# A change to a kernel

A Trainium2 kernel in Tile. Each change is traced through the code before it is run; then its result is given, and at the end why.

## The inputs

From the reference program:

~~~python
D_MODEL = 1024
BATCH = 1
SEQ = 1024
DEPTH = 2
N_MIXERS = 2
RMS_EPS = 1e-6
ROPE_THETA = 10000.0
Q_BLOCK = 128
MAX_POS_OFFSET = 4096
DA_HEADS = 8
DA_QK_DIM = 64
DA_V_DIM = 2 * DA_QK_DIM
DA_WIDTH = DA_HEADS * DA_V_DIM
MLA_HEADS = 8
MLA_Q_LORA = 384
MLA_KV_LORA = 256
MLA_NOPE = 128
MLA_ROPE = 64
MLA_V = 128
MLA_WIDTH = MLA_HEADS * MLA_V
MLA_IN = MLA_Q_LORA + MLA_KV_LORA + MLA_ROPE + MLA_WIDTH
kernel_name = "hybrid_diffattn_mla_adaln_encoder"
_drawn_inputs = setup_inputs
def setup_inputs(seed: int = 0) -> dict:
    key = jax.random.key(seed)
    ks = jax.random.split(key, 24)
    f32 = jnp.float32
    nrm = lambda k, shape, fan_in: jax.random.normal(k, shape, f32) * (fan_in ** -0.5)
    gain = lambda k, n: 1.0 + 0.02 * jax.random.normal(k, (n,), f32)
    D = D_MODEL
    x = jax.random.normal(ks[0], (BATCH, SEQ, D), f32)
    c = jax.random.normal(ks[1], (BATCH, D), f32)
    offs = jax.random.randint(ks[2], (BATCH, 1), 0, MAX_POS_OFFSET, dtype=jnp.int32)
    positions = offs + jnp.arange(SEQ, dtype=jnp.int32)[None, :]
    return {
        "x": x,
        "c": c,
        "positions": positions,
        "ada_w0": nrm(ks[3], (D, 3 * D), D),
        "ada_b0": 0.02 * jax.random.normal(ks[4], (3 * D,), f32),
        "norm_g0": gain(ks[5], D),
        "w_in0": nrm(ks[6], (D, 4 * DA_WIDTH), D),
        "lam_q1": 0.1 * jax.random.normal(ks[7], (DA_QK_DIM,), f32),
        "lam_k1": 0.1 * jax.random.normal(ks[8], (DA_QK_DIM,), f32),
        "lam_q2": 0.1 * jax.random.normal(ks[9], (DA_QK_DIM,), f32),
        "lam_k2": 0.1 * jax.random.normal(ks[10], (DA_QK_DIM,), f32),
        "subln_g": gain(ks[11], DA_V_DIM),
        "w_out0": nrm(ks[12], (DA_WIDTH, D), DA_WIDTH),
        "ada_w1": nrm(ks[13], (D, 3 * D), D),
        "ada_b1": 0.02 * jax.random.normal(ks[14], (3 * D,), f32),
        "norm_g1": gain(ks[15], D),
        "w_in1": nrm(ks[16], (D, MLA_IN), D),
        "q_a_norm_g": gain(ks[17], MLA_Q_LORA),
        "w_q_b": nrm(ks[18], (MLA_Q_LORA, MLA_HEADS * (MLA_NOPE + MLA_ROPE)), MLA_Q_LORA),
        "kv_a_norm_g": gain(ks[19], MLA_KV_LORA),
        "w_kv_b": nrm(ks[20], (MLA_KV_LORA, MLA_HEADS * (MLA_NOPE + MLA_V)), MLA_KV_LORA),
        "w_out1": nrm(ks[21], (MLA_WIDTH, D), MLA_WIDTH),
        "final_norm_g": gain(ks[22], D),
    }
def setup_inputs(seed=0):
    import zlib
    import numpy as np
    out = dict(_drawn_inputs(seed))
    spreads = {}
    factors = {'ada_b0': 2.765,
     'norm_g0': 6.017,
     'lam_q1': 200.0,
     'lam_k1': 64.0,
     'lam_q2': 8.0,
     'lam_k2': 8.0,
     'subln_g': 6.983,
     'ada_b1': 4.924,
     'norm_g1': 8.0,
     'q_a_norm_g': 8.0,
     'kv_a_norm_g': 8.0,
     'final_norm_g': 19.962}
    for name, (base, spread) in spreads.items():
        noise = np.random.default_rng([zlib.crc32(name.encode()), seed]).standard_normal(out[name].shape)
        drawn = base * np.exp(spread * noise) if base else spread * noise
        out[name] = __import__('jax').numpy.asarray(drawn.astype(out[name].dtype))
    for name, factor in factors.items():
        out[name] = (out[name] * factor).astype(out[name].dtype)
    return out
~~~

## The kernel

This version passes the check below. Parts that the changes do not touch are left out, as marked.

~~~python
import math
from contextlib import ExitStack, nullcontext
import numpy as np
import concourse.bass as bass
import concourse.tile as tile
from concourse import mybir
from concourse._compat import with_exitstack
from concourse.masks import make_identity
F32 = mybir.dt.float32
F32R = mybir.dt.float32r
I32 = mybir.dt.int32
BF16 = mybir.dt.bfloat16
# ... lines 13 to 20 left out
NT = T // P
KT = D // P
HF = 512
NH = 8
QL = 384
KVL = 256
EPS = 1e-6
_W = [("norm_g0", KT), ("ada_bsh0", KT), ("ada_bsc0", KT), ("norm_g1", KT), ("ada_bsh1", KT),
      ("ada_bsc1", KT), ("subln_g", 1), ("q_a_norm_g", 3), ("kv_a_norm_g", 2), ("inv", 1), ("ada_bg0", KT), ("ada_bg1", KT)]
VEC, NVEC = {}, 0
for _n, _c in _W:
    VEC[_n] = (NVEC, _c)
    NVEC += _c
DEF = 7
ROT = 3
DEF1 = 0
FILL0 = ((1, 2, 1, 1, 1, 0), (1, 1, 1, 1, 1, 1)) * 3 + ((1, 2, 1, 1, 1, 0), (1, 1, 1, 1, 1, 0))
FILL1 = ((1, 0, 1, 0), (0, 1, 0, 0)) * 4
# ... lines 39 to 48 stand in the diff
FILL7 = ((0, 1, 2, 1, 1, 0),) + ((0, 1, 1, 1, 1, 0),) * 2
G_WAIT = 5
G1_AT = 7
VB = (3, 3)
WV1 = 3
ADA_B = 4
X1_AT = 6
HL_V = (0, 1)
SKEW1 = 3
X_ACT0 = (0, 2)
X_CUT = 256
WARM = (8, 9)
SIN_AT = (4, 5, 7)
FIN_LAG = 1
SKEW = 1
PADL = 96 // 4
PADR = 96 // 4
GUARD = 2.0 ** 40
# ... lines 67 to 70 left out
def f32v(ap):
    return ap.bitcast(F32)
@with_exitstack
def trunk(ctx: ExitStack, tc: tile.TileContext, A, out):
    nc = tc.nc
    SP, PE, V, S, G = nc.sync, nc.tensor, nc.vector, nc.scalar, nc.gpsimd
    def pool(stack, name, bufs=1, side="left", space=None):
        kw = dict(name=name, bufs=bufs, reuse_waits="tile")
        if space is not None:
            kw["space"] = space
            if space == DRAM:
                kw.pop("reuse_waits")
# ... lines 83 to 106 left out
                return psa.tile([P, HF], F32, name=name, tag="acc", bufs=2)
# ... lines 108 to 112 left out
    wst = pool(ctx, "wst", side="right")
# ... lines 114 to 132 left out
    for l in range(2):
        a_ = const.tile([P, KT], F32, name=f"moda{l}")
        b_ = const.tile([P, KT], F32, name=f"modb{l}")
        mods.append((part(f"norm_g{l}"), part(f"ada_bsh{l}"), part(f"ada_bsc{l}"), a_, b_))
# ... lines 137 to 144 left out
        G.tensor_tensor(out=y, in0=w, in1=mhalf[:, :n], op=ALU.pow)
# ... lines 146 to 153 left out
    def mm3(psum, ah, al, bh, bl, first, last, skip=False):
        PE.matmul(psum, ah, bh, start=first, stop=False, skip_group_check=skip)
        PE.matmul(psum, ah, bl, start=False, stop=False, skip_group_check=skip)
        mm3.last = PE.matmul(psum, al, bh, start=False, stop=last, skip_group_check=skip).ins
    mk = {}
    def behind(eng):
        return tc.issue_after(mk[eng]) if eng in mk else nullcontext()
    def in_turn(ins):
        return tc.keep_in_program_order(ins) if mk else ins
    def load_strip(srcs, nks, wp=None, pair_of=None):
        return split_strip(fetch_strip(srcs, nks), wp, pair_of)
    def fetch_strip(srcs, nks):
        raws = []
        for src, nk in zip(srcs, nks):
            raw = wst.tile([P, HF], F32, name="wraw", tag="wraw", bufs=2)
            fetch_strip.last = SP.dma_start(raw[:, : nk * P], src).ins
            raws.append((raw, nk))
        return raws
    def split_strip(raws, wp=None, pair_of=None):
        hi, lo = [], []
        for raw, nk in raws:
            h_, l_ = split_raw(raw, nk, wp, pair_of)
            hi += h_
            lo += l_
        return hi, lo
    def split_raw(raw, nk, wp=None, pair_of=None):
        hi, lo = [], []
        n = nk * P
        if pair_of:
            h_, l_ = pair_of()
        else:
            h_ = (wp or wst).tile([P, HF], F32R, name="wh", tag="whl", bufs=4 if wp else 6)
            l_ = (wp or wst).tile([P, HF], F32R, name="wl", tag="whl", bufs=4 if wp else 6)
        with behind("S"):
            cp = S.copy(h_[:, :n], raw[:, :n])
        sub = (V if pair_of else G).tensor_sub(l_[:, :n], raw[:, :n], f32v(h_[:, :n]))
        if not pair_of:
            in_turn(sub)
        for k in range(nk):
            hi.append(h_[:, k * P : (k + 1) * P])
            lo.append(l_[:, k * P : (k + 1) * P])
        load_strip.last = cp.ins
# ... lines 196 to 198 left out
        acc = bank("acc", "acc")
# ... lines 200 to 204 left out
    def gen_half(w, rhs, half, consume):
        hi, lo = w
        n = len(hi)
        for k in range(n):
            if k == 0:
                acc = bank("acc", "acc")
            rh, rl = rhs[k][half]
            mm3(acc, hi[k], lo[k], rh, rl, k == 0, k == n - 1)
            if k == n - 1:
                consume(acc)
            yield
    def gen_strips(items, ready):
        n = len(ready)
        raws = items[n][0]()
        for i, (_, rhs, consume) in enumerate(items):
# ... lines 220 to 222 left out
            for half in range(2):
                for k, _ in enumerate(gen_half(w, rhs, half, lambda acc, half=half, consume=consume: consume(acc, half))):
                    if half == 1 and k in at:
                        for a, b in zip(nxt, split_raw(*raws.pop(0))):
# ... lines 227 to 231 left out
    class Side:
# ... lines 233 to 236 left out
        def tick(self):
            if self.q:
                t = self.q.pop(0)
# ... lines 240 to 245 left out
    class Stream:
# ... lines 247 to 249 left out
        def step(self, n):
            for _ in range(n):
                if next(self.gen, self) is self:
# ... lines 253 to 255 left out
    def rope(rp, acc, half, scale, eng=G, add=V):
        cs = slice(half * HF, half * HF + HF)
        raw = rp.tile([P, HF], F32, name="rp_raw", tag="rp", bufs=6)
# ... lines 259 to 266 left out
        r_ = eng.tensor_mul(r, raw, cosT[:, cs])
        if eng is G:
# ... lines 269 to 273 left out
        def fin():
            if add is not G:
                with behind("V"):
                    V.tensor_add(r, r, sw)
            return r
        return rot, fin
# ... lines 280 to 294 left out
    def store_v(l, sp, acc, tt, fh, tag="vst", bufs=None):
        v = sp.tile([P, 2, HF], F32R, name="v_hl", tag=tag, bufs=bufs or VB[l])
        store_v.act = S.copy(v[:, 0, :], acc).ins
# ... lines 298 to 303 left out
    def load_v(vp, l, h):
        vt = []
        for th in range(2):
            t = vp.tile([P, 2, 4, P], F32R, name="vt", tag="vt", bufs=3)
            SP.dma_start(f32v(t), vS[l][h // 4][h % 4, th])
            vt.append(t)
        return vt
    def transpose_p(p, pth, ptl, t, kh):
        tr = bank("tr", "tr", [P, 4, P])
        for j in range(4):
            kt = kh * 4 + j
            transpose_p.last = PE.transpose(tr[:, j, :], p[:, kt * P : (kt + 1) * P], ident).ins
        dst = slice(t * P, (t + 1) * P)
        mk["S"] = S.copy(pth[kh][:, :, dst], tr).ins
        mk["V"] = V.tensor_sub(ptl[kh][:, :, dst], tr, f32v(pth[kh][:, :, dst])).ins
# ... lines 319 to 325 left out
    def softmax_part(ap_, s_ps, zs, bufs=3):
        nm = sm.tile([P, 1], F32, name="nm")
        mk["V"] = V.reduce_max(nm, s_ps, axis=AX.X, negate=True).ins
        e = ap_.tile([P, T], F32, name="e", tag="e", bufs=bufs) if ap_ else s_ps
        mk["S"] = S.activation(e, s_ps, AF.Exp, bias=nm, scale=1.0, accum_out=zs).ins
# ... lines 331 to 339 left out
    def mod_load(src, mp, nb, tag="ada"):
        w = mp.tile([P, D], F32, name="ada", tag=tag, bufs=nb)
        mod_load.last = SP.dma_start(w, src).ins
# ... lines 343 to 345 left out
    def mod_pair(l, j, ws, c_):
# ... lines 347 to 350 left out
        return V.scalar_tensor_tensor(out=a_[:, js], in0=a_[:, js], scalar=1.0, in1=g[:, js], op0=ALU.add, op1=ALU.mult).ins
    def gen_mods(load, c2):
        g, bsh, bsc, a_, b_ = mods[1]
        for j in range(KT):
            for i, (bias, acc) in enumerate(((bsh, b_), (bsc, a_))):
# ... lines 356 to 362 left out
    def norm_x(ss, xs, on_act=()):
        y = inv_rms(ss, len(xs))
        for j, x_ in enumerate(xs):
# ... lines 366 to 370 left out
    def h_chunk(l, xn4, k, dst, hp, sub=G, wide=False, act=False, f32=None):
        _, _, _, a_, b_ = mods[l]
# ... lines 373 to 383 left out
        h_chunk.act = S.activation(hh, tr[:, :n, :], AF.Identity, bias=bk, scale=ak).ins
        if act:
            h_chunk.act = S.activation(tmp, tr[:, :n, :], AF.Identity, bias=bk, scale=ak).ins
        else:
            V.tensor_scalar(tmp, tr[:, :n, :], ak, bk, op0=ALU.mult, op1=ALU.add)
        return sub.tensor_sub(hl, tmp, f32v(hh)).ins
    stH = ExitStack()
    Hp = pool(stH, "H", side="right")
    h0 = [[(Hp.tile([P, HF], F32R, name=f"h0h{k}_{f}"), Hp.tile([P, HF], F32R, name=f"h0l{k}_{f}")) for f in range(2)] for k in range(KT)]
# ... lines 393 to 398 left out
    pg = pool(stG, "pg")
    p1 = pool(st1, "p1a")
    def load_x(half, j):
# ... lines 402 to 405 left out
        for i, piece in enumerate(x_):
            n = D // len(x_)
            load_x.last = SP.dma_start(piece, A["x"][half * 4 + j, :, i * n : i * n + n]).ins
        return x_
    def sq_piece(piece, dst, on_act):
        n = piece.shape[1]
        if on_act:
            junk = p1.tile([P, D], BF16, name="junk", tag="junk", bufs=1)
            return S.activation(junk[:, :n], piece, AF.Square, accum_out=dst)
        junk = p1.tile([P, D], BF16, name="junk2", tag="h32", bufs=2)
        return V.tensor_tensor_reduce(out=junk[:, :n], in0=piece, in1=piece, scale=1.0, scalar=0.0, op0=ALU.mult, op1=ALU.add, accum_out=dst)
    def sq_halves(pieces, dst):
        other = sm.tile([P, 1], F32, name="xs2")
        sq_piece(pieces[0], dst, True)
        sq_piece(pieces[1], other, False)
        V.tensor_add(dst, dst, other)
    def fetch_wv(src):
        raw = p1b.tile([P, HF], F32, name="wvr", tag="wvr", bufs=2)
        SP.dma_start(raw, src)
        return raw
    def load_wv(src, eng=G):
        return split_wv(fetch_wv(src), eng)
    def split_wv(raw, eng=G):
# ... lines 429 to 435 stand in the diff
    def keep_busy(n):
        for _ in range(n):
            PE.matmul(warm[:, 0:P], ones, ones, start=True, stop=True)
    crow = p1.tile([P, D], F32, name="crow", tag="ada", bufs=ADA_B)
    th = p1.tile([P, D], F32, name="cth", tag="ada", bufs=ADA_B)
    SP.dma_start(crow[0:1, :], A["c"])
    xs0 = [load_x(0, 0)]
    xs0 += [load_x(0, j) for j in range(1, 4)]
    keep_busy(WARM[0])
    def ada0(j, i):
        return mod_load(A["ada_ss0"][j, i], p1, ADA_B)
    wm0 = [ada0(0, i) for i in range(2)]
    posi = p1.tile([P, 256], I32, name="posi", tag="rot", bufs=3)
    ang = p1.tile([P, 256], F32, name="ang", tag="rot", bufs=3)
    kk = p1.tile([P, 256], F32, name="kk", tag="rot", bufs=3)
    def angles():
        V.tensor_copy(ang, posi)
        V.tensor_scalar(ang, ang, inv[:, 0:1], None, op0=ALU.mult)
# ... lines 454 to 469 left out
    c_act = S.activation(th[0:1, :], crow[0:1, :], AF.Tanh, scale=0.5).ins
    c_last = V.scalar_tensor_tensor(out=crow[0:1, :], in0=th[0:1, :], scalar=1.0, in1=crow[0:1, :], op0=ALU.add, op1=ALU.mult).ins
    cb = bank("cb", "cb", [P, D])
    for f in range(2):
        fs = slice(f * HF, f * HF + HF)
        spread = PE.matmul(cb[:, fs], ones[0:1, :], crow[0:1, fs], start=True, stop=True).ins
    with tc.issue_after(spread):
# ... lines 477 to 480 left out
    for j in range(3):
        with tc.issue_after(c_act if j in X_ACT0 else c_last):
# ... lines 483 to 489 left out
    h_chunk.act = S.mul(xs0[3][0][:, :X_CUT], xs0[3][0][:, :X_CUT], y0[3]).ins
# ... lines 491 to 494 left out
    def sines(n):
        with tc.issue_after(h_chunk.act):
# ... lines 497 to 502 left out
        if n == 2:
            with tc.issue_after(m_last):
                V.tensor_mul(kk, kk, kk)
                V.tensor_scalar(kk, kk, -2.0, 1.0, op0=ALU.mult, op1=ALU.add)
            with tc.issue_after(x_last):
# ... lines 508 to 515 left out
    wv0, wk0 = [], [[], []]
    def ada_pair():
        t = p1.tile([P, 2, HF], F32R, name="wq0", tag="ada", bufs=ADA_B)
        return t[:, 0, :], t[:, 1, :]
    mod_home = [lambda src: mod_load(src, p1, ADA_B)]
    mods_g = gen_mods(lambda src: mod_home[0](src), c2)
    m_last = None
    for k in range(-1, KT + SKEW):
        if k + 1 < KT:
            wm = wm0 if k < 0 else [ada0(k + 1, i) for i in range(2)]
            vraw = fetch_wv(A["w_v0"][k + 1, 0])
            if k + 2 in (1, 4):
                with tc.issue_after(mod_load.last):
# ... lines 529 to 531 left out
            if k < 0:
                with tc.issue_after(h_chunk.act):
                    wv0.append(split_wv(vraw))
            with tc.issue_after(m_last) if m_last else nullcontext():
                m_last = mod_pair(0, k + 1, wm, cb)
            if k >= 0:
                with tc.issue_after(m_last):
                    next(angle_steps, None)
        if k < 0:
            with tc.issue_after(m_last):
                x_rest(0)
                x_rest(1)
        if k == 0:
            with tc.issue_after(m_last):
                x_rest(2)
                x_rest(3)
        if k == X1_AT:
            with tc.issue_after(mod_load.last):
                qraw = fetch_strip([A["w_s0"][0, 0, f] for f in range(2)], [4, 4])
            with tc.issue_after(fetch_strip.last):
                xs1 = [load_x(1, j) for j in range(4)]
            x_last = load_x.last
            with tc.issue_after(h_chunk.act):
                wq0 = split_strip(qraw, None, ada_pair)
            q_split = load_strip.last
        if 0 <= k < KT:
            h_chunk(0, xs0, k, h0[k][0], p1, act=True)
            if k % 4 == 0:
                with tc.issue_after(h_chunk.act):
                    for d_, w_ in zip(wk0, split_strip(kraw)):
                        d_ += w_
            if k + 1 < KT:
                with tc.issue_after(h_chunk.act):
                    wv0.append(split_wv(vraw))
# ... lines 566 to 569 left out
        k0, (wh, wl) = k - SKEW, wv0[k - SKEW]
        hh, hl = h0[k0][0]
        for tt in range(4):
            c_ = slice(tt * P, (tt + 1) * P)
            PE.matmul(vacc[tt], hh[:, c_], wh, start=k0 == 0, stop=False)
            PE.matmul(vacc[tt], hh[:, c_], wl, start=False, stop=False)
        PE.matmul(kacc, wk0[0][k0], hh, start=k0 == 0, stop=False)
        PE.matmul(kacc, wk0[1][k0], hh, start=False, stop=False)
        for tt in range(4):
            PE.matmul(vacc[tt], hl[:, tt * P : (tt + 1) * P], wh, start=False, stop=k0 == KT - 1)
        PE.matmul(kacc, wk0[0][k0], hl, start=False, stop=k0 == KT - 1)
    ssa, ssb = [sm.tile([P, 2], F32, name="xss") for _ in range(2)]
    with tc.issue_after(m_last):
        for j in range(2):
            sq_piece(xs1[j][0], ssa[:, j : j + 1], False)
    with tc.issue_after(h_chunk.act):
        for j in range(2):
            sx = sm.tile([P, 1], F32, name="xs2")
            sq_piece(xs1[2 + j][0], ssb[:, j : j + 1], True)
            sq_piece(xs1[2 + j][1], sx, True)
            V.tensor_add(ssb[:, j : j + 1], ssb[:, j : j + 1], sx)
    norm_x(ssa, xs1[:2])
    yb = inv_rms(ssb, 2)
    for j in range(2):
        V.tensor_scalar(xs1[2 + j][0], xs1[2 + j][0], yb[:, j : j + 1], None, op0=ALU.mult)
        S.mul(xs1[2 + j][1], xs1[2 + j][1], yb[:, j : j + 1])
    load_tables()
    qacc = strip_half(wq0, h0, 0)
    q_mm = mm3.last
    for tt in range(4):
        store_v(0, p1b, vacc[tt], tt, 0)
# ... lines 601 to 607 stand in the diff
        if k >= SKEW1:
            k0 = k - SKEW1
            hh, hl = h0[k0][1]
            for tt in range(4):
                c_ = slice(tt * P, (tt + 1) * P)
                mm3(vacc[tt], hh[:, c_], hl[:, c_], wv0[k0][0], wv0[k0][1], k0 == 0, k0 == KT - 1)
    for tt in range(4):
        store_v(0, p1, vacc[tt], 4 + tt, 0, "xt", 6)
    def v0_tile(tt, fh, wv):
        half, tl = tt // 4, tt % 4
        acc = bank("acc", "vps")
        c_ = slice(tl * P, (tl + 1) * P)
        for k in range(KT):
            hh, hl = h0[k][half]
            mm3(acc, hh[:, c_], hl[:, c_], wv[k][0], wv[k][1], k == 0, k == KT - 1)
        if tt < V_LATE:
            store_v(0, p1b, acc, tt, fh)
        else:
            store_v(0, pm, acc, tt, fh, "ada", 3)
    KS, QS, GZ = {}, {}, {}
    def k_done(h):
        def f(acc, half):
            rot, fin = rope(wp, acc, half, 1.0, *[G if h else V] * 2)
            def g():
                t = a0a.tile([P, 2, HF], F32R, name="ks", tag="ks", bufs=4)
                stack_k(t, r.pop() if r else fin())
                KS.setdefault(h, [None, None])[half] = t
            r = []
            sum_ = [lambda: r.append(fin()), None] if h else []
            side.add(*[None] * ROT, rot, *[None] * (DEF - 1 - ROT), *sum_, g)
        return f
    def q_done(h):
        def f(acc, half):
            rot, fin = rope(wp, acc, half, SC0, *[G if h else V] * 2)
            def g():
                qa = a0a.tile([P, 2, HF], F32R, name="qa", tag="qs", bufs=4)
                qb = a0a.tile([P, 2, HF], F32R, name="qb", tag="qs", bufs=4)
# ... lines 645 to 651 stand in the diff
        th = tp.tile([P, HF], F32, name="zth", tag="rp", bufs=6)
        gz = wst.tile([P, HF], F32, name="gz", tag="gz", bufs=3)
        S.activation(th, acc, AF.Tanh, scale=0.5)
        silu_gate.last = V.scalar_tensor_tensor(out=gz, in0=th, scalar=1.0, in1=acc, op0=ALU.add, op1=ALU.mult).ins
        return gz
    def z_done(h):
        def f(acc, half):
            GZ.setdefault(h, [None, None])[half] = silu_gate(wp, acc)
        return f
    def strip0(kind, h):
        return lambda: fetch_strip([A["w_s0"][kind, h, f] for f in range(2)], [4, 4])
    items = []
    for h in range(NH):
        items += [(strip0(1, h), h0, k_done(h)), (strip0(0, h), h0, q_done(h)), (strip0(2, h), h0, z_done(h))]
    wv1 = [load_wv(A["w_v0"][k, 1], V) for k in range(WV1)]
    with tc.issue_after(store_v.act):
        wv1 += [load_wv(A["w_v0"][k, 1], V) for k in range(WV1, KT)]
    with tc.issue_after(h_last):
# ... lines 670 to 683 stand in the diff
    stm = ExitStack()
    pm = pool(stm, "pm")
    mod_home[0] = lambda src: mod_load(src, pm, 3)
    stream0 = Stream(gen_strips(items[2:], [wz0]))
    lam4 = p1b.tile([P, 4, 64], F32, name="lam4", tag="lam", bufs=1)
    with tc.issue_after(mod_load.last):
        SP.dma_start(lam4, A["lam"].to_broadcast([P, 4, 64]))
    lp = sm.tile([P, 2], F32, name="lp")
    for i in range(2):
        V.tensor_mul(lam4[:, 2 * i, :], lam4[:, 2 * i, :], lam4[:, 2 * i + 1, :])
        V.reduce_sum(lp[:, i : i + 1], lam4[:, 2 * i, :], axis=AX.X)
    S.activation(lp, lp, AF.Exp)
    V.tensor_sub(neglam, lp[:, 1:2], lp[:, 0:1])
# ... lines 697 to 704 stand in the diff
        ql = slice(ti * P, (ti + 1) * P)
        zs = [zz[:, ti : ti + 1], sm.tile([P, 1], F32, name="z1")]
        es = []
        qa, qb = QS[h][half]
        for c in range(2):
            s_ps = bank("sc", "s", [P, T])
            for src, fst in ((qa, True), (qb, False)):
                for kc in range(2):
                    PE.matmul(s_ps[:, kc * HF : (kc + 1) * HF], src[:, c, ql], KS[h][kc][:, c, :], start=fst, stop=not fst)
            with tc.issue_after(combined[-1]) if c == 0 and combined else nullcontext():
                es.append(softmax_part(None if c else ep, s_ps, zs[c], 1 if ep is a0a else 3))
            mid(c)
        e0, e1 = es
        z0, z1 = zs
        V.reciprocal(z1, z1)
        V.tensor_scalar(z1, z1, z0, neglam[:, 0:1], op0=ALU.mult, op1=ALU.mult)
        combined.append(V.scalar_tensor_tensor(out=e0, in0=e1, scalar=z1[:, 0:1], in1=e0, op0=ALU.mult, op1=ALU.add).ins)
        return e0
    first, combined = [], []
    for tt in range(8):
        if tt == V_LATE:
            psum("ps2", sc=2, tr=1, pv=1)
            zz0 = sm.tile([P, 4], F32, name="zz")
            first += [zz0, q_tile(0, 0, 0, zz0, a0a, lambda c: None if c else v0_tile(V_LATE, 1, wv1))]
        for _ in range(MODS[tt]):
            next(mods_g)
        for t in pend[2 + 2 * tt : 4 + 2 * tt] if tt else ():
            with tc.issue_after(silu_gate.last):
                t()
        if tt != V_LATE:
            v0_tile(tt, 1, wv1)
    assert next(mods_g, 0) == 0
    stm.close()
    st1b.close()
    st2b = ExitStack()
    a0b = pool(st2b, "a0b")
    for n, nb in (("osq", 4), ("o", 2)):
        a0b.tile([P, HF], F32, name=n, tag=n, bufs=nb)
    def finish(o, y, l, h, half, dst, ap_, dgs):
        if dst is None:
            b, rb = bcast_rows(ap_, y, "osq", 4)
            def scale():
                in_turn(G.tensor_mul(t3(o), t3(o), rb))
                hooks.append(lambda: hooks.append(store))
            def store():
                SP.dma_start(oF[l][h, half], o)
            if l == 0 and (h, half) >= (NH - 2, 1):
                hooks.append(lambda: hooks.append(scale))
            else:
                hooks.append(scale)
# ... lines 755 to 765 left out
    def subln(o, sq, zz, half, h, dst):
# ... lines 767 to 770 left out
        def rest():
# ... lines 772 to 775 left out
            fin = sm.tile([P, 4], F32, name="sl_f")
            V.tensor_mul(fin, zz, zz)
            V.scalar_tensor_tensor(out=w, in0=fin, scalar=P * EPS / GUARD ** 2, in1=pt[:, 0:4], op0=ALU.mult, op1=ALU.add)
            V.scalar_tensor_tensor(out=fin, in0=fin, scalar=FMAX / GUARD ** 2, in1=w, op0=ALU.mult, op1=ALU.is_ge)
            V.tensor_scalar(w, w, 3.0e38, None, op0=ALU.min)
            y = rsqrt(w, 4)
            in_turn(G.tensor_mul(y, y, fin))
# ... lines 783 to 785 left out
        if dst is None:
            (hooks if h < NH - 1 else rests).append(rest)
# ... lines 788 to 813 left out
    def run_tails(fill):
        prev, last = tails
        prev.turn(1)
        fill(0)
        last.turn(0)
# ... lines 819 to 821 left out
        last.turn(1)
        fill(2)
        last.pv(0)
        last.pv(1)
        tails[:] = [None, None]
    def after_scores(fill, n):
        prev, last = tails
        if last:
            last.turn(0)
# ... lines 831 to 841 left out
    def attn0(h, fills, extra=None, late=None):
# ... lines 843 to 851 left out
        for qp in range(4):
            half = qp // 2
            if qp % 2 == 0:
                zz = first.pop(0) if first else sm.tile([P, 4], F32, name="zz")
            for t in range(2):
# ... lines 857 to 866 left out
                if first:
                    e0 = first.pop()
# ... lines 869 to 876 left out
        if late:
            run_tails(lambda i: extra(8 + i))
            while hooks:
                hooks.pop(0)()
            return ctx_["late"]
    def gate_steps0():
# ... lines 883 to 885 left out
        for j in range(KT):
            while len(w) < min(2, KT - j):
                with tc.issue_after(mod_load.last):
                    w.append(mod_load(A["ada_g0"][j + len(w)], pg, 2))
# ... lines 890 to 892 left out
            with behind("V"):
                mod_dot(w.pop(0), part("ada_bg0")[:, js], gcol[:, js], c2)
# ... lines 895 to 899 left out
            t = pg.tile([P, D], F32, name=name, tag="ada", bufs=2)
# ... lines 901 to 927 left out
        for h, wait in ((0, 46), (1, 54)):
# ... lines 929 to 935 left out
            for _ in combine(a11, a12, a21, a22):
# ... lines 937 to 943 left out
    def combine(a11, a12, a21, a22):
        in_turn(G.tensor_add(a22, a21, a22))
        in_turn(G.tensor_sub(a21, a11, a21))
        yield
        in_turn(G.tensor_sub(a11, a22, a11))
        in_turn(G.tensor_sub(a12, a12, a11))
        yield
# ... lines 951 to 953 left out
    def gate_step0():
        nonlocal slot0
        next(gate0, None)
# ... lines 957 to 959 left out
    class Seven:
# ... lines 961 to 969 left out
        def load(self, home, src):
            ins = SP.dma_start(f32v(home[1]), src)
            self.last = ins.ins
            if mk and not self.l:
                tc.keep_in_program_order(ins)
            return *home, f32v(home[1])
        def split_a(self, n, h, eng=V):
            raw = self.kept[n][h]
            hi, lo, raw = self.raws.pop((n, h, "A")) if raw is None else (*self.home_a(n), raw)
            self.put(raw, hi, lo, eng)
            self.A[n, h] = hi, lo
        def split_w(self, n, h):
            hi, lo, raw = self.raws.pop((n, h, "W"))
            self.put(raw, hi, lo, G)
            self.W[n, h] = hi, lo
        def put(self, raw, hi, lo, eng):
            with behind("S"):
                S.copy(hi, raw)
            sub = eng.tensor_sub(lo, raw, f32v(hi))
            if eng is G:
                in_turn(sub)
                self.sub = sub.ins
# ... lines 992 to 995 left out
        def splits(self, n):
            for h in range(4):
                self.split_a(n, h)
                yield
                self.split_w(n, h)
                yield
        def mm(self, n, acc, h, i, c=slice(0, HF), start=False):
# ... lines 1003 to 1015 left out
    class Pre7:
        def __init__(self, sv, done):
            self.sv, self.done, self.n = sv, done, 0
        def step(self):
# ... lines 1020 to 1023 left out
            if not h and not i:
# ... lines 1025 to 1027 left out
                ssq_at.append(self.accs[1])
            with tc.issue_after(transpose_p.last):
# ... lines 1030 to 1035 left out
    def pair(pl, name):
        return pl.tile([P, HF], F32R, name=name + "h"), pl.tile([P, HF], F32R, name=name + "l")
    k0 = {}
# ... lines 1039 to 1042 left out
    def home_w0(n, h):
# ... lines 1044 to 1046 left out
        elif n == 0 and h < 2:
            pl, tag, nb = wst, "whl", 6
        elif n == 5 and h < 2:
# ... lines 1050 to 1052 left out
    def keep_p1(accs):
        for acc in accs:
# ... lines 1055 to 1057 left out
            p1s.append(t)
# ... lines 1059 to 1061 left out
    def extra0(i):
# ... lines 1063 to 1069 left out
        sv = sv0
# ... lines 1071 to 1076 left out
        def both(n, h):
            sv.split_a(n, h, G)
            sv.split_w(n, h)
        if i == Z_LAST:
            stream0.step(99)
            side.flush()
            stW.close()
            stH.close()
            xp = pool(stX, "xp", side="right")
            pw = pool(stO, "pw0", side="right")
            k0["o"] = pw.tile([P, HF], F32, name="o7")
            k0["sq"] = wst.tile([P, HF], F32, name="sq7", tag="gz", bufs=3)
            for n in ("11", "21", "12"):
                k0[n] = pw.tile([P, HF], F32, name="k" + n)
            sv.kept[0][3], sv.kept[1][3] = k0["11"], k0["12"]
            fa(0, 0, 1)
            fw(0, 1)
            sv.split_w(0, 0)
        if i == 3:
            fw(0, 2)
            fa(0, 2)
            fw(0, 3)
            tc.keep_in_program_order(SP.dma_start(k0["11"], oF[0][3, 0]))
# ... lines 1100 to 1108 stand in the diff
            rests.pop(0)()
        if i == 4:
            for h in range(2):
                fw(1, h)
                fa(1, h)
        if i == 5:
            fw(1, 2)
            fa(1, 2)
            fw(1, 3)
        if i == 6:
            tc.keep_in_program_order(SP.dma_start(k0["21"], oF[0][3, 1]))
            k0["pair"] = [pw.tile([P, HF], F32, name="ob", tag="ob", bufs=4) for _ in range(4)]
            for t, (hh, half) in zip(k0["pair"], ((2, 0), (6, 0), (2, 1), (6, 1))):
                tc.keep_in_program_order(SP.dma_start(t, oF[0][hh, half]))
        if i == 8:
            sv.split_w(1, 3)
# ... lines 1125 to 1133 stand in the diff
        o, sq = k0["o"], k0["sq"]
        head_out(o_, o, sq)
        def f():
            fin = subln(o, sq, zz, 1, NH - 1, o)
            for n, t in ((2, k0["11"]), (3, sq), (4, k0["12"]), (5, k0["21"]), (6, o)):
                sv0.kept[n][3] = t
            def g():
                fin()
                V.tensor_add(sq, k0["21"], o)
                V.tensor_sub(k0["21"], k0["11"], k0["21"])
                V.tensor_sub(k0["11"], sq, k0["11"])
                V.tensor_sub(k0["12"], k0["12"], k0["11"])
            return g
        return f
    tail0 = attn0(NH - 1, lambda i: FILL7[i] if i <= Z_LAST else (0,) * 6, extra0, late0)
    SP.dma_start(k0["12"], oF[0][NH - 1, 0])
    assert next(gate0, 0) == 0
    stT.close()
# ... lines 1152 to 1171 left out
        for tt in range(4 * g, 4 * g + 4):
            SP.dma_start(xf[tt][:, halves[f]], A["x"][tt][:, halves[f]])
    def add_p1(rows, f):
        for i, t in enumerate(p1s):
            with tc.issue_after(sv0.sub):
                G.tensor_add(xf[rows + i][:, halves[f]], xf[rows + i][:, halves[f]], t)
    def add0(tt, acc, f, final=False):
# ... lines 1179 to 1182 left out
            S.activation(junk, xf[tt][:, halves[f]], AF.Square, accum_out=(ssa, ssb)[f][tt // 4][:, tt % 4 : tt % 4 + 1])
    def group0(gi):
        fulls = [[x_] for x_ in xf[4 * gi : 4 * gi + 4]]
        V.tensor_add(ssa[gi], ssa[gi], ssb[gi])
        norm_x(ssa[gi], fulls, (2, 3) if gi else (1, 3))
        def chunk(k):
            if gi == 1:
                h1[k][1] = xt2k("h1h"), xt2k("h1l")
                h1f[k] = ut(f"h1f{k}", dt=F32)
            else:
                h1[k][0] = [h1p.tile([P, HF], F32R, name="h1_" + x_, tag="h1", bufs=16) for x_ in "hl"]
            lm["V"] = h_chunk(1, fulls, k, h1[k][gi], p3x, V, f32=h1f[k] if gi else None)
            if gi == 0:
                lm["h"] = h_chunk.act
        if gi == 0:
            side.add(*[None] * G_WAIT)
        side.add(*[lambda k=k: chunk(k) for k in ((0, 4, 1, 5, 2, 6, 3, 7) if gi else range(KT))])
    def step(sp, i):
# ... lines 1201 to 1206 stand in the diff
        sv0.fetch_w(2, h)
    for h in range(2):
        sv0.fetch_a(2, h)
    load_x0(0, 0)
    Z = pre0.accs
    Y += [bank("y", "oy") for _ in range(4)]
    for h in range(4):
        for i in range(2, 4):
            sv0.mm(0, Y[i], h, i, start=True)
        if h == 0:
            tail_b = tail0()
    for i in range(2):
        sv0.mm(1, Z[i], 3, i, start=True)
    sv0.fetch_a(2, 2)
    sv0.fetch(3)
    load_x0(0, 1)
    Z += [bank("tr", "oz", [P, HF]) for _ in range(2)]
# ... lines 1224 to 1229 left out
    with tc.issue_after(e_last):
        for _ in sp:
            pass
# ... lines 1233 to 1251 left out
    for n, rows, acc, f in ((3, 4, Z, 1), (4, 0, Z, 1), (5, 4, Y, 1), (6, 4, Y, 0)):
        sp = sv0.splits(n + 1) if n < 6 else None
        if n == 5:
            for h in range(4):
                sv0.fetch_w(6, h)
            w6 = sv0.last
        for i in range(4):
# ... lines 1259 to 1276 left out
            if i == 1 and n == 5:
                raws = [[], []]
                with tc.issue_after(w6):
                    for k, (tag, nb) in enumerate((("wraw", 2), ("gz", 3))):
                        for f in range(2):
                            raw = wst.tile([P, HF], F32, name="wraw", tag=tag, bufs=nb)
                            SP.dma_start(raw, A["w_s1"][k, f])
                            raws[k].append((raw, 4))
            if i > 1 and n == 6:
                w4.append(split_strip(raws.pop(0), h1p if i == 3 else None))
# ... lines 1287 to 1307 left out
        return wp.tile([P, HF], dt, name=name, tag="rp", bufs=6)
    def kp_half(half, acc):
        rot, fin = rope(wp, acc, half, 1.0)
        def g():
            rot()
            r = fin()
# ... lines 1314 to 1322 left out
    def stage(eng):
        return tc.issue_after(lm[eng])
    def combos():
# ... lines 1326 to 1330 left out
        def split_t():
            n, k, t, dst = todo_.pop(0)
# ... lines 1333 to 1338 left out
        def step(n, k, x, y, dst, y2=None, x2=None):
# ... lines 1340 to 1348 left out
            todo_.append((n, k, t, dst))
# ... lines 1350 to 1371 left out
    def half_and_norm(w, half, consume):
        for k, _ in enumerate(gen_half(w, h1, half, consume)):
# ... lines 1374 to 1376 left out
    def lora(idx, dst, gvec, width, ws=None, first=None):
        n = len(idx)
        craw = [[None, None] for _ in range(n)]
        sums, last = [None, None], [None, None]
        def put(i, half, acc):
# ... lines 1382 to 1384 left out
            if i == 0:
                sums[half] = lr.tile([P, HF], F32, name="csum", tag="csum", bufs=2)
                lm["S"] = S.activation(sums[half], acc, AF.Square).ins
            else:
                s2 = rpt("csq")
                lm["S"] = S.activation(s2, acc, AF.Square).ins
                if i < n - 1:
                    lm["V"] = V.tensor_add(sums[half], sums[half], s2).ins
                else:
                    last[half] = s2
        def norm(half):
            pt = bank("tr", "cps", [P, 4, P])
            for j in range(4):
                for t in (sums[half], last[half]):
                    PE.matmul(pt[:, 0, j : j + 1], t[:, j * P : (j + 1) * P], ones[:, 0:1], start=t is sums[half], stop=t is last[half])
# ... lines 1400 to 1403 left out
            def rest():
# ... lines 1405 to 1408 left out
                norms.append(split)
# ... lines 1410 to 1417 left out
            norms.append(lambda: norms.append(rest))
        for i, si in enumerate(idx):
            w = ws
            if i or ws is None:
                raws = fetch_strip([A["w_s1"][si, f] for f in range(2)], [4, 4])
                with tc.issue_after(lm["h"]):
                    w = split_strip(raws)
            for half in range(2):
# ... lines 1426 to 1429 left out
                if i == n - 1:
                    norms.append(lambda half=half: norm(half))
    def first_halves(put):
        nonlocal p4
        g0 = kp_half(0, strip_half(w4[0], h1, 0))
        for _ in gen_half(w4[1], h1, 0, put):
# ... lines 1436 to 1441 left out
        for _ in range(17):
            side.add(None, None, lambda: next(cg), None, None)
        accs = []
        for _ in gen_half(w4[0], h1, 1, accs.append):
# ... lines 1446 to 1450 left out
    def z_fetch(p, parts):
        for m, f in parts:
            raw = p4.tile([P, HF], F32, name="zraw", tag="zraw", bufs=6)
            SP.dma_start(raw, A["w_s1"][6 + 2 * p + m, f])
            zraw.append(raw)
# ... lines 1456 to 1458 left out
        for half in range(2):
# ... lines 1460 to 1470 left out
        for _ in range(1, NH // 2):
# ... lines 1472 to 1489 left out
    zq = [next(zw), next(zw)]
    def product(rhs):
        hi, lo = zq.pop(0)
        zq.append(next(zw, None))
        acc = bank("acc", "zacc")
# ... lines 1495 to 1501 left out
        acc = product(h1q(1, 0))
# ... lines 1503 to 1509 left out
        acc = product(TC[3])
# ... lines 1511 to 1513 left out
        acc = product(TC[1])
# ... lines 1515 to 1526 left out
    def load_wk(fh):
        for k in range(2):
            raw = wst.tile([P, HF], F32, name="wvr", tag="wraw", bufs=2)
            SP.dma_start(raw, A["w_v1"][k, fh])
            h_, l_ = [pv1.tile([P, HF], F32R, name="wv" + x_, tag="wv1", bufs=4) if fh else ut("wv" + x_, True) for x_ in "hl"]
            V.tensor_copy(h_, raw)
            (V if fh else G).tensor_sub(l_, raw, f32v(h_))
            wk[k][fh] = (h_, l_)
    def v1_tile(tt, fh, sp, *buf):
        acc = bank("acc", "vps")
# ... lines 1537 to 1542 left out
    def load_ck(dst, n0, order):
        for i, half in order:
            dst[i][half] = ut("ckh"), ut("ckl")
            for j, t in enumerate(dst[i][half]):
                SP.dma_start(f32v(t), cS[n0 + i, half, j])
    kraw = []
    def late_z(i):
        if i == 0:
            load_ck(CK, 3, [(k, half) for half in range(2) for k in range(2)])
            for name, nk in (("w_qr", 3), ("w_kn", 2), ("w_qn", 3)):
                raw = p4.tile([P, HF], F32, name="zraw", tag="zraw", bufs=6)
                SP.dma_start(raw[:, : nk * P], A[name][0])
                kraw.append((raw, nk))
# ... lines 1556 to 1565 left out
    for tt in range(NT):
# ... lines 1567 to 1625 left out
        yield from pair_steps(1)
    def pair_steps(h, sv=None):
        a = [ap3.tile([P, HF], F32, name="oa", tag="ob", bufs=nob) for _ in range(4)]
        a11, a12, a21, a22 = a
        for t, (hh, half) in zip(a, ((h, 0), (h + 4, 0), (h, 1), (h + 4, 1))):
            SP.dma_start(t, oF[1][hh, half])
        yield
        in_turn(G.tensor_add(a22, a21, a22))
        in_turn(G.tensor_sub(a21, a11, a21))
        in_turn(G.tensor_sub(a11, a22, a11))
        in_turn(G.tensor_sub(a12, a12, a11))
        if h == 2:
            for n, t in ((2, a11), (3, a22), (4, a12), (5, a21)):
                sv.kept[n][2] = t
        yield
        for n, t in ((0, a22), (1, a11), (2, a21), (3, a12)):
            SP.dma_start(sS[1][n, h], t)
        yield
# ... lines 1644 to 1650 stand in the diff
            S.copy(hi, acc)
            V.tensor_sub(lo, acc, f32v(hi))
            KN.setdefault(h, [None, None])[half] = (hi, lo)
        return f
    def qn_done(h):
        def f(acc, half):
            hi, lo = xt2k("qn_h"), xt2k("qn_l")
            S.mul(hi, acc, SC1)
            V.scalar_tensor_tensor(out=lo, in0=acc, scalar=SC1, in1=f32v(hi), op0=ALU.mult, op1=ALU.subtract)
            QN.setdefault(h, [None, None])[half] = (hi, lo)
        return f
    def qp_done(h):
        def f(acc, half):
            rot, fin = rope(wp, acc, half, SC1, G, V if h or not half else G)
            def g():
                qa = ap.tile([P, 2, HF], F32R, name="qpa", tag="qps", bufs=4)
                qb = ap.tile([P, 2, HF], F32R, name="qpb", tag="qps", bufs=4)
                stack_q(qa, qb, fin())
                QP.setdefault(h, [None, None])[half] = qa, qb
# ... lines 1670 to 1675 stand in the diff
    def strip_l1(name, i, nk):
        return lambda: fetch_strip([A[name][i]], [nk])
    items, steps1 = [], []
    for h in range(NH):
        items += [(strip_l1("w_kn", h, 2), CK, kn_done(h)), (strip_l1("w_qn", h, 3), CQ, qn_done(h))]
        if h % 2 == 0:
            items.insert(2 * h + h // 2 + (h > 0), (strip_l1("w_qr", h // 2, 3), CQ, qp_done(h)))
        steps1.append(16 if h % 2 == 0 else 10)
    stream1 = Stream(gen_strips(items, ws1))
    def scores1(h, half, ti, zz):
        c = h % 2
        ql = slice(ti * P, (ti + 1) * P)
        s_ps = bank("sc", "s1", [P, T])
        qh, qlo = QN[h][half]
        qa, qb = QP[h - c][half]
        ops = [
            (qh[:, ql], lambda kc: KN[h][kc][0]),
            (qh[:, ql], lambda kc: KN[h][kc][1]),
            (qlo[:, ql], lambda kc: KN[h][kc][0]),
# ... lines 1695 to 1697 left out
        for i, (lhs, rhs) in enumerate(ops):
# ... lines 1699 to 1704 left out
    def attn1(h, fills, extra=None, late=None):
        def open_(half):
            ctx_["gz"] = wst.tile([P, HF], F32, name="gz1", tag="gz", bufs=3)
            SP.dma_start(ctx_["gz"], zS[h, half])
        def close(half, o_, zz):
            if late and half == 1:
                ctx_["late"] = late(o_, zz, ctx_["gz"])
                return
            o = ap2.tile([P, HF], F32, name="o1", tag="o", bufs=2)
            V.scalar_tensor_tensor(out=o, in0=o_, scalar=0.5, in1=ctx_["gz"], op0=ALU.mult, op1=ALU.mult)
            V.reciprocal(zz, zz)
            finish(o, zz, 1, h, half, None, ap2, None)
        ctx_ = dict(pool=ap, l=1, h=h, open=open_, close=close)
        for qp in range(4):
            half = qp // 2
            if qp % 2 == 0:
                zz = first1.pop(0) if first1 else sm.tile([P, 4], F32, name="zz1")
            for t in range(2):
                ti = (qp * 2 + t) % 4
                fl = fills(qp * 2 + t)
                def fill(i):
                    if fl[i]:
                        stream1.step(fl[i])
                if first1:
                    e = first1.pop()
                else:
                    e = scores1(h, half, ti, zz)
                    fill(0)
                    after_scores(fill, 1)
                tails[:] = [tails[1], Tail(qp, t, e, zz, ctx_)]
                if extra:
                    extra(qp * 2 + t)
        if late:
            run_tails(lambda i: extra(8 + i))
            while hooks:
                hooks.pop(0)()
            return ctx_["late"]
    stream1.step(6)
    v1_left = list(range(NT))
    for n, steps in zip(V1_AT, (steps1[0] - 6, 0)):
        for tt in v1_left[:n]:
            v1_tile(tt, 1, ap, "pt", 6)
        del v1_left[:n]
        stream1.step(steps)
    side.flush()
    psum("ps5", sc=2, tr=1, pv=1)
    zz0 = sm.tile([P, 4], F32, name="zz1")
    first1 += [zz0, scores1(0, 0, 0, zz0)]
    for tt in v1_left:
        v1_tile(tt, 1, ap, "pt", 6)
    stv.close()
# ... lines 1756 to 1763 stand in the diff
    assert next(gate1, 0) == 0
    stp.close()
    stw.close()
    stC.close()
    stO = ExitStack()
    op = pool(stO, "OT1", side="right")
    pw = pool(stO, "pw1", side="right")
    def home_a1(n):
        if n in (2, 3, 6):
            return xt2k("oah"), xt2k("oal")
        return [op.tile([P, HF], F32R, name="oa" + x_, tag="ab", bufs=16) for x_ in "hl"]
    def home_w1(n, h):
        pl, tag, nb = (p6, "wp", 16) if n in (2, 3, 5) else (pw, "wo", 12) if n or h < 2 else (wst, "whl", 6)
        return [pl.tile([P, HF], F32R, name="wo" + x_, tag=tag, bufs=nb) for x_ in "hl"]
    sv = Seven(1, home_a1, home_w1)
    ap3, nob, p6 = pw, 4, None
    o7 = [op.tile([P, HF], F32, name="o17"), op.tile([P, HF], F32, name="dg17")]
# ... lines 1781 to 1783 left out
    sv.kept[0][3], sv.kept[1][3] = a11_, a12_
    def extra1(i):
# ... lines 1786 to 1800 left out
        if 1 <= i <= 4:
            sv.split_a(0, i - 1, G)
            sv.split_w(0, i - 1)
# ... lines 1804 to 1807 left out
        if 4 <= i <= 5:
            next(pair2, None)
        if i == 5:
            sv.split_a(1, 0, G)
            sv.split_a(1, 1, G)
            fw(1, 2, 3)
        if i == 6:
            sv.split_a(1, 2, G)
            sv.split_w(1, 0)
            fa(2, 0, 1)
        if i == 7:
            sv.split_w(1, 1)
        for _ in range(PRE1[i]):
# ... lines 1821 to 1834 left out
    tail1 = attn1(NH - 1, lambda i: (0, 0, 0, 0), extra1, late1)
# ... lines 1836 to 1842 left out
    held = []
# ... lines 1844 to 1847 left out
    def add_to(tt, acc, f, a=0, b=HF, piece=False):
# ... lines 1849 to 1851 left out
        if not piece:
            return add.ins
# ... lines 1854 to 1858 left out
        if final and tt == NT - 1:
            with tc.issue_after(add.ins):
                held.pop()()
# ... lines 1862 to 1867 left out
        if not final:
            return add.ins
# ... lines 1870 to 1873 left out
        elif early:
            scale(tt, rsqrt8k(w)[:, 0:1])
        elif tt == 3:
            y4.append(rsqrt(w4, 4))
            G.tensor_scalar(y4[0], y4[0], -8192.0, None, op0=ALU.mult)
    def scale(tt, y):
# ... lines 1880 to 1884 left out
        if tt == NT - 2:
            held.append(second)
# ... lines 1887 to 1891 left out
        for tt in range(4 * g, 4 * g + 4):
            SP.dma_start(xs_[tt][:, halves[f]], x1S[tt][:, halves[f]])
    for h in range(2, 4):
        sv.split_w(1, h)
    sv.split_a(1, 3, G)
# ... lines 1897 to 1911 left out
    def step(gen, i):
        for _ in range((3, 3, 2, 0)[i]):
            next(gen)
    Z = [bank("z", "oz") for _ in range(4)]
    sp = sv.splits(2)
    for h in range(4):
        for i in range(4):
            sv.mm(1, Z[i], h, i, start=True)
        with tc.issue_after(e_last):
# ... lines 1921 to 1941 left out
    for n, first, rows, acc, f, piece in ((3, True, 4, Z, 1, False), (4, False, 0, Z, 1, True), (5, False, 4, Y, 1, True)):
        sp = sv.splits(n + 1)
        for i in range(4):
# ... lines 1945 to 1950 left out
            if n == 5:
                with tc.issue_after(add):
# ... lines 1953 to 1958 left out
    for tiles, a, b in LAST1:
        acc = {i: bank("z", "oyb") if a else Y[i] for i in tiles}
# ... lines 1961 to 1971 left out
    I = {k: np.asarray(v) for k, v in inputs.items()}
# ... lines 1973 to 2035 left out
~~~

## The check

Each version is built for the chip and then run in the instruction-level simulator with its race detector on. The run must end, and the outputs must be finite and agree with the reference within bounds. A version can fail by a data race, a semaphore race, a deadlock, NaN or inf, wrong values, a read of memory that it has not written, or a refusal by the build. The simulator fills memory that was never written with NaN and refuses most reads of bytes that still belong to an earlier tile. Tile gives a tile its slot at its first write; tiles of one tag take their slots in the order in which the code first writes them, while other ready work may be reordered; a deadlock over slots is found when the kernel is built.

## Change 1, to the kernel above

~~~diff
--- before.py
+++ after.py
@@ -39,10 +39,10 @@
 SPL1 = 2
 Z_PRE = 16
 V_LATE = 6
-MODS = (2, 1, 1, 1, 0, 0, 0, 0)
+MODS = (2, 2, 2, 2, 2, 1, 0, 0)
 V1_AT = (3, 2)
 NORM_AT = 5
-PRE0 = (0, 0, 0, 0, 1, 2, 2, 2, 3, 2, 2)
+PRE0 = (0, 0, 0, 0, 1, 2, 2, 3, 2, 2, 2)
 PRE1 = (0, 0, 0, 0, 0, 0, 0, 1, 1, 1, 1)
 LAST1 = (((0, 1), 0, HF), ((2,), 0, HF), ((3,), 0, 256), ((3,), 256, HF))
 Z_LAST = 2
@@ -429,7 +429,7 @@
         h_ = p1b.tile([P, HF], F32R, name="wvh", tag="wv", bufs=16)
         l_ = p1b.tile([P, HF], F32R, name="wvl", tag="wv", bufs=16)
         S.copy(h_, raw)
-        eng.tensor_sub(l_, raw, f32v(h_))
+        split_wv.last = eng.tensor_sub(l_, raw, f32v(h_)).ins
         return h_, l_
     psum("ps1", accx=3, tr=1, cb=1)
     warm = bank("acc", "warm")
@@ -601,7 +601,7 @@
     vacc = [bank("acc", "vacc") for _ in range(4)]
     for k in range(KT + SKEW1):
         if k < KT:
-            if k > 0:
+            if 0 < k < 6:
                 next(mods_g)
             with tc.issue_after(q_split), tc.issue_after(q_mm):
                 h_last = h_chunk(0, xs1, k, h0[k][1], p1, V if k in HL_V else G, k % 2 == 1)
@@ -645,7 +645,7 @@
                 stack_q(qa, qb, r.pop() if r else fin())
                 QS.setdefault(h, [None, None])[half] = qa, qb
             r = []
-            sum_ = [lambda: r.append(fin()), None][: 1 + (h < 5)] if h else []
+            sum_ = [lambda: r.append(fin()), None] if 0 < h < 5 else []
             side.add(*[None] * ROT, rot, *[None] * (DEF - 1 - ROT), *sum_, g)
         return f
     def silu_gate(tp, acc):
@@ -670,14 +670,12 @@
         k_done(0)(kacc, 0)
     with tc.issue_after(mod_load.last):
         z0raw = fetch_strip([A["w_s0"][2, 0, f] for f in range(2)], [4, 4])
-    for i, _ in enumerate(gen_half(wk0, h0, 1, lambda acc: k_done(0)(acc, 1))):
-        if i % 4 == 3:
-            next(mods_g)
+    for _ in gen_half(wk0, h0, 1, lambda acc: k_done(0)(acc, 1)):
+        pass
     wz0 = split_strip(z0raw)
     q_done(0)(qacc, 0)
-    for i, _ in enumerate(gen_half(wq0, h0, 1, lambda acc: q_done(0)(acc, 1))):
-        if i % 4 == 3:
-            next(mods_g)
+    for _ in gen_half(wq0, h0, 1, lambda acc: q_done(0)(acc, 1)):
+        pass
     st1.close()
     st2a = ExitStack()
     a0a = pool(st2a, "a0a")
@@ -697,8 +695,9 @@
     V.tensor_scalar(neglam, neglam, -LAM0, None, op0=ALU.add)
     pend = [t for t in side.q if t]
     side.q.clear()
-    for t in pend[:4]:
-        t()
+    with tc.issue_after(split_wv.last):
+        for t in pend[:4]:
+            t()
     turn = 0
     stream0.step(Z_PRE)
     def q_tile(h, half, ti, zz, ep, mid=lambda i: None):
@@ -1100,9 +1099,7 @@
         if i == 4:
             sv.split_a(0, 0, G)
             both(0, 1)
-            sv.split_a(0, 2, G)
-        if i == 5:
-            sv.split_w(0, 2)
+            both(0, 2)
         for n, h in ((), (), (), (), (), ((0, 3),), ((1, 0), (1, 1)), ((1, 2),), (), (), ())[i]:
             both(n, h)
         while rests:
@@ -1125,9 +1122,6 @@
             a11, a12, a21, a22 = k0["pair"]
             for n, t in ((2, a11), (3, a22), (4, a12), (5, a21)):
                 sv.kept[n][2] = t
-            k0["sum"] = combine(*k0["pair"])
-        if i > 7:
-            next(k0["sum"], None)
         for _ in range(PRE0[i]):
             pre0.step()
     def late0(o_, zz):
@@ -1201,6 +1195,8 @@
         for _ in range((3, 3, 2, 0)[i]):
             next(sp)
     sv0.split_a(1, 3, G)
+    for _ in combine(*k0["pair"]):
+        pass
     e_last = mk["S"]
     assert pre0.n == 15
     for h in range(4):
@@ -1644,7 +1640,7 @@
     gate1 = gate_steps()
     st5 = ExitStack()
     ap = pool(st5, "attn1")
-    KN, QN, QP, late_q = {}, {}, {}, []
+    KN, QN, QP, late_q, first_q = {}, {}, {}, [], []
     def kn_done(h):
         def f(acc, half):
             hi, lo = xt2k("kn_h"), xt2k("kn_l")
@@ -1670,6 +1666,8 @@
             side.add(None, rot, *[None] * DEF1)
             if h and half:
                 late_q.append(g)
+            elif half:
+                first_q.append(g)
             else:
                 side.add(g)
         return f
@@ -1756,8 +1754,12 @@
     ap2 = pool(st5, "attn1b")
     stp = ExitStack()
     ap3, nob = pool(stp, "attn1c", side="right"), 8
+    def amid1(i):
+        next(gate1, None)
+        if i and first_q:
+            first_q.pop()()
     for h in range(NH - 1):
-        attn1(h, lambda i: FILL1[i], lambda i: next(gate1, None))
+        attn1(h, lambda i: FILL1[i], amid1)
         while late_q:
             late_q.pop(0)()
         stream1.step(sum(steps1[: h + 2]) - stream1.count)
~~~

### Trace

1. Hunks in order.
 - `MODS`, `PRE0`: new per-trip counts for `mods_g` and `pre0`.
 - `split_wv.last`: records the subtract.
 - `if 0 < k < 6`: fewer `mods_g` steps in the second V half.
 - `q_done`: the `fin` slot in the side queue goes for h >= 5.
 - The two `gen_half` loops lose their `next(mods_g)`.
 - `pend[:4]` goes behind `split_wv.last`.
 - `split_w(0, 2)` moves from trip 5 to trip 4.
 - `combine` on `k0["pair"]` leaves `extra0` and runs after `sv0.split_a(1, 3, G)`.
 - Layer 1: `first_q` holds the half 1 stack of `qp_done(0)`, and `amid1` pops it.

2. Does `mods_g` still end exactly at `assert next(mods_g, 0) == 0`? Old calls: k = 1..7 gives 7, two loops of 8 trips give 2 each, MODS gives 2+1+1+1 = 5, total 16. New calls: k = 1..5 gives 5, MODS gives 2+2+2+2+2+1 = 11, total 16. `gen_mods` has KT = 8 times 2 inner trips, which also makes 16. The count agrees.

3. The home of the mod tiles changes after `st1.close()`. Loads made after `mod_home[0] = lambda src: mod_load(src, pm, 3)` land in `pm`, tag "ada", 3 slots of 4096 B. Before, 11 steps preceded the close and now 5 do. If the generator prefetches, a p1 tile was held across the close in the old version too, with the same parity (11 and 5 are both odd). The body of `gen_mods` is left out, so no more is claimed.

4. The same pm tag takes `store_v(0, pm, acc, tt, fh, "ada", 3)` for tt = 6, 7, shape [P, 2, HF], again 4096 B. The last mod step is at trip 5, before `v0_tile(5, ...)`; tile 6 is written in trip 6. Any load slot a V store wants belongs to a mod read traced earlier, so no wait points forward in the code. Results `a_` and `b_` live in `const`, and their reader `h_chunk(1, ...)` comes far later.

5. `split_wv.last` before its use: the last call is `load_wv(A["w_v0"][k, 1], V)` for k = 7, so it is a VectorE instruction, and the edge touches only VectorE work of `pend[:4]`. Can that subtract depend on `pend`? It needs raw data, its ScalarE copy and a "wv" slot. The slots (16, eight pairs) come from `wv0`, whose last readers are the `mm3` calls of the half 1 V loop, all traced earlier. The copy's predecessor `store_v.act` drains `vacc`, also earlier. `pend[:4]` holds `rot, g` for both halves of K head 0, whose results feed later scores only. There is no cycle. ScalarE and VectorE are strict FIFO per the Trainium skill's TensorE page, so one VectorE instruction placed behind an earlier-traced one cannot jam the queue.

6. `q_done` for h = 5: the list was three None, rot, three None, fin, g (9 entries) and is now 8. `r` stays empty, so `r.pop() if r else fin()` calls `fin()`. With `add` = G, `fin` skips the VectorE add and returns `r`; the GpSimd part is in left-out lines of `rope`, and `rot` still precedes `g`.

7. Could `g` now claim a "qs" slot (4, two per half) before the old head's scores are traced? `FILL0` gives 47 steps per head against 48 of work, so the stream lags by at least one step per head; during `attn0(4)` the lag is at least 4. Assuming one side tick per step (the call lines are left out), K halves finish at 8 and 16 with 10 entries each, ending at 18 and 28; q half 0 then ends at 36 and half 1 at 44, plus a lag of at least 4, about 48 or later. The last tile's scores are traced after 42 steps. So the write still follows its readers, and being earlier only helps `QS[5]` to exist in time. Tick spacing stays the one assumption here.

8. `PRE0` sums: old 1+2+2+2+3+2+2 = 14, new 1+2+2+3+2+2+2 = 14, so `assert pre0.n == 15` is unchanged. Cumulative counts differ only after trip 7: 8 instead of 7. The operands available by then are (0,0), (0,1), (0,2) from trip 4, (0,3) from trip 5, (1,0), (1,1) from trip 6, and (1,2) from trip 7, the same set with which the old trip 8 began. An eighth or ninth step at trip 7 needs at most those. The body of `Pre7.step` is left out.

9. `both(0, 2)` at trip 4 pops `(0, 2, "W")` and `(0, 2, "A")`; `fw(0, 2)` and `fa(0, 2)` ran at trip 3. The splits are GpSimd subtracts in SBUF, which is legal, and there is no PSUM operand.

10. `combine` had three `next` calls at i = 8, 9, 10: first block, second block, end. The new loop runs both. Tiles are from `pw` ("ob", 4), a pool of `stO`; the passing code reads them as `kept[2][2]` to `kept[5][2]` in later products, so they are alive. Does any reader come before the new place? `kept[2][2]` to `kept[5][2]` are read by `split_a(n, 2)` for n >= 2, and the first explicit call is through `sv0.splits(2)`, which comes after `e_last = mk["S"]`. Calls before it are `split_w(0, 0)`, `split_a(0, 0, G)`, `both(0, ...)`, `both(1, ...)`, `split_w(1, 3)` and `split_a(1, 3, G)`. `late0` touches `k0["11"]`, "12", "21", "sq" and "o", not the pair. Left-out lines 1152 to 1171 show nothing either way. The in-place order a22, a21, a11, a12 is unchanged, and `in_turn` keeps it on GpSimd. The GpSimd neighbour before is the split; Tile's tracked dependencies supply the semaphores between Q7 cores.

11. `first_q`: `qp_done(0)` half 1 adds `rot` to the side queue, and it is traced by `side.flush()` at the latest, before `psum("ps5", ...)`. Its `g` runs in `amid1(1)`, after tile 1 of `attn1(0)`. The first score needing `QP[0][1]` is tile index 4 (half = 4 // 4 = 1). `scores1(0, 0, 0, zz0)` reads half 0 only, which still goes through `side.add(g)`. The name is therefore filled three tiles early.

12. Slots for that delay: "qps" has 4; `QP[0]` takes all four, and `QP[2]` half 0 is produced much later, since `FILL1` gives 12 steps in `attn1(0)` covering kn1 and qn1 (10) and two of kn2. `r` holds one of six "rp" tiles for two more tiles; kn and qn use `xt2k`, not "rp", so nothing printed exhausts the tag. For this half `add` is G, so `fin()` is only a return. `next(gate1, None)` is still called on every trip.

13. Weighing: no fault was followed to an end. The riskiest new access is the delayed `combine` on the pair, closed by its place before `sv0.splits(2)` is used; next is the earlier `qs` write, ordered after tile 7's scores by the lag count. The forecast is a pass, with doubt left for the hidden bodies.

Verdict before the run: it passes the check (chance of passing: 86 in 100).

### Result

The version passed the check.

## Why change 1 passed

A near version deadlocked:

~~~text
DeadlockException: Deadlock detected!
Tile rp_r_970 (needed by I-976, InstTensorTensor from kernel.py::267) is waiting for a slot of tag 'rp' of pool 'wp0' (bufs=6); all of that tag's slots are held by rp_r_915, rp_r_953, rp_raw_968, rp_sw_914, rp_sw_952, rp_sw_969.
Tile vps_1251 (needed by I-1252, InstMatmult from kernel.py::155) is waiting for a slot of tag 'acc' of pool 'psacc' (bufs=2); all of that tag's slots are held by acc_1032, acc_1061.
Tile wraw_1594 (needed by I-1595, InstDMACopy from kernel.py::169) is waiting for a slot of tag 'wraw' (without tag= or offset=, a tile's tag is its name) of pool 'wst' (bufs=2); all of that tag's slots are held by wraw_1088, wraw_1090.
[cut]
~~~

From that version to this one:

~~~diff
--- before.py
+++ after.py
@@ -430,5 +430,5 @@
         l_ = p1b.tile([P, HF], F32R, name="wvl", tag="wv", bufs=16)
         S.copy(h_, raw)
-        eng.tensor_sub(l_, raw, f32v(h_))
+        split_wv.last = eng.tensor_sub(l_, raw, f32v(h_)).ins
         return h_, l_
     psum("ps1", accx=3, tr=1, cb=1)
@@ -696,4 +696,7 @@
     pend = [t for t in side.q if t]
     side.q.clear()
+    with tc.issue_after(split_wv.last):
+        for t in pend[:4]:
+            t()
     turn = 0
     stream0.step(Z_PRE)
@@ -725,5 +728,5 @@
         for _ in range(MODS[tt]):
             next(mods_g)
-        for t in pend[2 + 2 * tt : 4 + 2 * tt] if tt else pend[:4]:
+        for t in pend[2 + 2 * tt : 4 + 2 * tt] if tt else ():
             with tc.issue_after(silu_gate.last):
                 t()
~~~

The near version broke at the six-slot "rp" tag. Each rope takes "raw", "sw" and "r". In the near version K head 0's two halves still hold `rp_sw_914`, `rp_r_915`, `rp_sw_952`, `rp_r_953`, and the next rope holds `rp_raw_968` and `rp_sw_969`: six, so `rp_r_970` waits.

The K tiles are freed by the K closures, `pend[:4]`. There those ran in trip 0 under `tc.issue_after(silu_gate.last)`. `silu_gate` first writes `zth`, also tag "rp", later in the code than `rp_r_970`. By the settled rule, tiles of one tag are first written in code order. So `zth` waits for `rp_r_970`, `rp_r_970` for the K closures, and those for `silu_gate.last`: a cycle found at build. The held `acc_1032` and `acc_1061` are likely the z accumulators, and the "wraw" wait likely follows.

Here `with tc.issue_after(split_wv.last):` puts `pend[:4]` behind a V-weight subtract on tag "wv", which needs no "rp" slot, and before `stream0.step(Z_PRE)`. The K closures can finish and free four slots. Before the change the same four ran at that place with no added edge. The later closures, from `pend[4:6]` on, may wait for `silu_gate.last` because the freed slots let `zth` be written.

On a chip. No chip run of this version is shown, and a pass in the simulator leaves that open.

The trace in hindsight. The forecast was right, and step 5 did look at the deciding edge, but it closed it by a reason that does not hold. Step 5: "one VectorE instruction placed behind an earlier-traced one cannot jam the queue". `silu_gate.last` is also an earlier-traced VectorE instruction in the near version, and that version deadlocked through "rp" slots. Step 5 counted "wv" slots only, never "rp"; the run settles that slot question. Step 13 named `combine` as riskiest instead. The recounted sums (16 and 16 mod steps, 14 and 14 in `PRE0`, 47 in `FILL0`, 12 in `FILL1`) hold as sums of the tables. Step 12 is wrong that `attn1(0)` runs 12 steps: its tile 0 takes `e = first1.pop()`, and `fill(0)` and `after_scores(fill, 1)` stand in the `else`, so the 2 steps of `FILL1[0]` are skipped and 10 run, which cover kn1 and qn1 and none of kn2; its conclusion that `QP[2]` comes later stands. Step 7's lag rests on 47 steps in every head, and whether `attn0(0)` skips its first fill in the same way is in left-out lines. Steps 3, 7, 8 and 10 leaned on left-out lines.

To carry over. When an issue-after edge is added to work that frees slots, check whether its target, or anything the target waits for, must first write a tile of that same tag later in the code than a tile still waiting for those slots.
